# Order of the down-bias term and expert 0's combine within expert 1 of the MoE tensor-engine stream

A Trainium2 kernel in raw Bass, reviewed for correctness before it was run.

## The reference

~~~python
import math
import jax, jax.numpy as jnp
from jax import lax
import numpy as np
D_MODEL = 1024
BATCH = 1
SEQ = 256
DEPTH = 1
DEC_BATCH = 8
DEC_SEQ = 4
PAST_LEN = 2048
PAGE_SIZE = 128
D_MIX = D_MODEL
D_ATTN = D_MIX // 2
D_SSM = D_MIX - D_ATTN
HEAD_DIM = 64
N_HEADS = D_ATTN // HEAD_DIM
N_KV_HEADS = 2
GQA_GROUP = N_HEADS // N_KV_HEADS
WINDOW = 128
SSM_GROUP = 16
N_SSM_GROUPS = D_SSM // SSM_GROUP
SSM_STATE = 64
N_EXPERTS = 32
TOP_K = 4
D_FF = D_MODEL
SWIGLU_LIMIT = 7.0
SWIGLU_ALPHA = 1.702
MOE_BLOCK = 128
RMS_EPS = 1e-6
NEG_INF = -1e30
D_KV = N_KV_HEADS * HEAD_DIM
D_IN_PROJ = D_ATTN + 2 * D_KV + D_SSM
kernel_name = 'hymba_swa_sink_s5_moe_step'
def _rmsnorm(x, g):
    x32 = x.astype(jnp.float32)
    y = x32 * lax.rsqrt(jnp.mean(x32 * x32, axis=-1, keepdims=True) + RMS_EPS)
    return (y * g.astype(jnp.float32)).astype(x.dtype)
def _project(xn, w_in, q_norm_g, k_norm_g):
    b_, s_ = xn.shape[:2]
    h = xn @ w_in
    q, k, v, u = jnp.split(h, [D_ATTN, D_ATTN + D_KV, D_ATTN + 2 * D_KV], axis=-1)
    q = _rmsnorm(q.reshape(b_, s_, N_KV_HEADS, GQA_GROUP, HEAD_DIM), q_norm_g)
    k = _rmsnorm(k.reshape(b_, s_, N_KV_HEADS, HEAD_DIM), k_norm_g)
    v = v.reshape(b_, s_, N_KV_HEADS, HEAD_DIM)
    return q, k, v, u
def _sink_attention(q, k, v, mask, sinks):
    s = jnp.einsum('...qkgd,...jkd->...kgqj', q.astype(jnp.float32), k.astype(jnp.float32)) * (HEAD_DIM ** -0.5)
    s = jnp.where(mask, s, NEG_INF)
    sink = jnp.broadcast_to(sinks.astype(jnp.float32).reshape(N_KV_HEADS, GQA_GROUP, 1, 1), s.shape[:-1] + (1,))
    p = jax.nn.softmax(jnp.concatenate([s, sink], axis=-1), axis=-1)[..., :-1]
    return jnp.einsum('...kgqj,...jkd->...qkgd', p.astype(v.dtype), v)
def _band_attention(q, k, v, sinks):
    b_, s_ = q.shape[:2]
    nb = s_ // WINDOW
    qb = q.reshape(b_, nb, WINDOW, N_KV_HEADS, GQA_GROUP, HEAD_DIM)
    def with_prev(t):
        t = t.reshape(b_, nb, WINDOW, N_KV_HEADS, HEAD_DIM)
        prev = jnp.concatenate([jnp.zeros_like(t[:, :1]), t[:, :-1]], axis=1)
        return jnp.concatenate([prev, t], axis=2)
    kband, vband = with_prev(k), with_prev(v)
    blk = jnp.arange(nb)[:, None, None]
    qpos = blk * WINDOW + jnp.arange(WINDOW)[None, :, None]
    kpos = (blk - 1) * WINDOW + jnp.arange(2 * WINDOW)[None, None, :]
    mask = (kpos <= qpos) & (kpos > qpos - WINDOW) & (kpos >= 0)
    o = _sink_attention(qb, kband, vband, mask[:, None, None], sinks)
    return o.reshape(b_, s_, D_ATTN)
def _window_cache_attention(q, k, v, cache_k, cache_v, sinks):
    b_, n_new = q.shape[:2]
    n_buf = cache_k.shape[1]
    k_all = jnp.concatenate([cache_k.astype(k.dtype), k], axis=1)
    v_all = jnp.concatenate([cache_v.astype(v.dtype), v], axis=1)
    qpos = n_buf + jnp.arange(n_new)[:, None]
    kpos = jnp.arange(n_buf + n_new)[None, :]
    mask = (kpos <= qpos) & (kpos > qpos - WINDOW)
    o = _sink_attention(q, k_all, v_all, mask, sinks)
    return o.reshape(b_, n_new, D_ATTN), k_all[:, n_new:], v_all[:, n_new:]
def _s5(u, h0_re, h0_im, lam_re, lam_im, b_re, b_im, c_re, c_im, d_skip, log_dt):
    b_, s_ = u.shape[:2]
    u32 = u.astype(jnp.float32).reshape(b_, s_, N_SSM_GROUPS, SSM_GROUP)
    dt = jnp.exp(log_dt.astype(jnp.float32))[:, None]
    l_re = jnp.minimum(lam_re.astype(jnp.float32), -1e-4)
    l_im = lam_im.astype(jnp.float32)
    mag = jnp.exp(l_re * dt)
    a_re = mag * jnp.cos(l_im * dt)
    a_im = mag * jnp.sin(l_im * dt)
    den = l_re * l_re + l_im * l_im
    n_re = a_re - 1.0
    z_re = (n_re * l_re + a_im * l_im) / den
    z_im = (a_im * l_re - n_re * l_im) / den
    br, bi = b_re.astype(jnp.float32), b_im.astype(jnp.float32)
    bb_re = z_re[..., None] * br - z_im[..., None] * bi
    bb_im = z_re[..., None] * bi + z_im[..., None] * br
    bu_re = jnp.einsum('bsgh,gph->bsgp', u32, bb_re)
    bu_im = jnp.einsum('bsgh,gph->bsgp', u32, bb_im)
    h0r, h0i = h0_re.astype(jnp.float32), h0_im.astype(jnp.float32)
    bu_re = bu_re.at[:, 0].add(a_re * h0r - a_im * h0i)
    bu_im = bu_im.at[:, 0].add(a_re * h0i + a_im * h0r)
    ar = jnp.broadcast_to(a_re, bu_re.shape)
    ai = jnp.broadcast_to(a_im, bu_im.shape)
    def combine(e1, e2):
        a1r, a1i, b1r, b1i = e1
        a2r, a2i, b2r, b2i = e2
        return (a2r * a1r - a2i * a1i, a2r * a1i + a2i * a1r,
                a2r * b1r - a2i * b1i + b2r, a2r * b1i + a2i * b1r + b2i)
    _, _, h_re, h_im = lax.associative_scan(combine, (ar, ai, bu_re, bu_im), axis=1)
    y = (jnp.einsum('bsgp,ghp->bsgh', h_re, c_re.astype(jnp.float32))
         - jnp.einsum('bsgp,ghp->bsgh', h_im, c_im.astype(jnp.float32))
         + d_skip.astype(jnp.float32) * u32)
    return y.reshape(b_, s_, D_SSM), h_re[:, -1], h_im[:, -1]
def _glu(y, w_glu, b_glu):
    z = jax.nn.gelu(y) @ w_glu.astype(jnp.float32) + b_glu.astype(jnp.float32)
    a, g = jnp.split(z, 2, axis=-1)
    return a * jax.nn.sigmoid(g)
def _clamped_swiglu(h):
    x_glu = jnp.minimum(h[..., ::2], SWIGLU_LIMIT)
    x_lin = jnp.clip(h[..., 1::2], -SWIGLU_LIMIT, SWIGLU_LIMIT)
    return x_glu * jax.nn.sigmoid(SWIGLU_ALPHA * x_glu) * (x_lin + 1.0)
def _moe(x2d, w_router, b_router, w_gate_up, b_gate_up, w_down, b_down):
    t_ = x2d.shape[0]
    n_assign = t_ * TOP_K
    logits = x2d.astype(jnp.float32) @ w_router.astype(jnp.float32) + b_router.astype(jnp.float32)
    top_v, top_i = lax.top_k(logits, TOP_K)
    gates = jax.nn.softmax(top_v, axis=-1)
    flat_e = top_i.reshape(-1)
    flat_tok = jnp.arange(n_assign, dtype=jnp.int32) // TOP_K
    flat_w = gates.reshape(-1)
    order = jnp.argsort(flat_e)
    sorted_e = flat_e[order]
    counts = jnp.bincount(flat_e, length=N_EXPERTS)
    padded = ((counts + MOE_BLOCK - 1) // MOE_BLOCK) * MOE_BLOCK
    pend = jnp.cumsum(padded)
    pstart = pend - padded
    ustart = jnp.cumsum(counts) - counts
    dest = pstart[sorted_e] + (jnp.arange(n_assign) - ustart[sorted_e])
    n_rows = ((n_assign + MOE_BLOCK - 1) // MOE_BLOCK + N_EXPERTS) * MOE_BLOCK
    row_tok = jnp.zeros((n_rows,), jnp.int32).at[dest].set(flat_tok[order])
    row_w = jnp.zeros((n_rows,), jnp.float32).at[dest].set(flat_w[order])
    nb = n_rows // MOE_BLOCK
    block_start = jnp.arange(nb) * MOE_BLOCK
    block_e = jnp.minimum(jnp.sum(pend[None, :] <= block_start[:, None], axis=1), N_EXPERTS - 1)
    x_rows = x2d[row_tok].reshape(nb, MOE_BLOCK, x2d.shape[-1])
    def expert_block(args):
        xb, e = args
        h = xb @ w_gate_up[e] + b_gate_up[e]
        return _clamped_swiglu(h) @ w_down[e] + b_down[e]
    out = lax.map(expert_block, (x_rows, block_e)).reshape(n_rows, -1)
    y = jax.ops.segment_sum(out.astype(jnp.float32) * row_w[:, None], row_tok, num_segments=t_)
    return y.astype(x2d.dtype)
def _layer(x, lp, cache_k, cache_v, h0_re, h0_im):
    xn = _rmsnorm(x, lp['norm_mix_g'])
    q, k, v, u = _project(xn, lp['w_in'], lp['q_norm_g'], lp['k_norm_g'])
    if cache_k is None:
        attn = _band_attention(q, k, v, lp['attn_sinks'])
        new_k, new_v = k[:, -WINDOW:], v[:, -WINDOW:]
    else:
        attn, new_k, new_v = _window_cache_attention(q, k, v, cache_k, cache_v, lp['attn_sinks'])
    y_ssm, h_re, h_im = _s5(u, h0_re, h0_im, lp['ssm_lambda_re'], lp['ssm_lambda_im'], lp['ssm_b_re'],
                            lp['ssm_b_im'], lp['ssm_c_re'], lp['ssm_c_im'], lp['ssm_d'], lp['ssm_log_dt'])
    ssm_o = _glu(y_ssm, lp['w_glu'], lp['b_glu']).astype(x.dtype)
    merged = jnp.concatenate([_rmsnorm(attn.astype(x.dtype), lp['attn_out_norm_g']),
                              _rmsnorm(ssm_o, lp['ssm_out_norm_g'])], axis=-1)
    x = x + merged @ lp['w_out']
    xn2 = _rmsnorm(x, lp['norm_ffn_g'])
    y_ff = _moe(xn2.reshape(-1, D_MODEL), lp['w_router'], lp['b_router'], lp['w_gate_up'],
                lp['b_gate_up'], lp['w_down'], lp['b_down'])
    x = x + y_ff.reshape(x.shape)
    return x, new_k, new_v, h_re, h_im
def setup_inputs(seed: int = 0) -> dict:
    key = jax.random.key(seed)
    ks = jax.random.split(key, 40)
    f32 = jnp.float32
    win_rows = min(WINDOW, PAST_LEN)
    def nrm(k, shape, scale):
        return jax.random.normal(k, shape, f32) * scale
    def gain(k, width):
        return 1.0 + nrm(k, (DEPTH, width), 0.02)
    lam_im = jnp.broadcast_to(math.pi * jnp.arange(SSM_STATE, dtype=f32), (DEPTH, N_SSM_GROUPS, SSM_STATE))
    return {
        'x_prompt': nrm(ks[0], (BATCH, SEQ, D_MODEL), 1.0),
        'x_sample': nrm(ks[1], (DEC_BATCH, DEC_SEQ, D_MODEL), 1.0),
        'cache_k': nrm(ks[2], (DEPTH, DEC_BATCH, win_rows, N_KV_HEADS, HEAD_DIM), 1.0),
        'cache_v': nrm(ks[3], (DEPTH, DEC_BATCH, win_rows, N_KV_HEADS, HEAD_DIM), 1.0),
        'state_ssm_re': nrm(ks[4], (DEPTH, DEC_BATCH, N_SSM_GROUPS, SSM_STATE), 0.1),
        'state_ssm_im': nrm(ks[5], (DEPTH, DEC_BATCH, N_SSM_GROUPS, SSM_STATE), 0.1),
        'norm_mix_g': gain(ks[6], D_MODEL),
        'w_in': nrm(ks[7], (DEPTH, D_MODEL, D_IN_PROJ), D_MODEL ** -0.5),
        'q_norm_g': gain(ks[8], HEAD_DIM),
        'k_norm_g': gain(ks[9], HEAD_DIM),
        'attn_sinks': nrm(ks[10], (DEPTH, N_HEADS), 0.5),
        'ssm_lambda_re': -0.5 + nrm(ks[11], (DEPTH, N_SSM_GROUPS, SSM_STATE), 0.01),
        'ssm_lambda_im': lam_im + nrm(ks[12], (DEPTH, N_SSM_GROUPS, SSM_STATE), 0.01),
        'ssm_b_re': nrm(ks[13], (DEPTH, N_SSM_GROUPS, SSM_STATE, SSM_GROUP), (2 * SSM_GROUP) ** -0.5),
        'ssm_b_im': nrm(ks[14], (DEPTH, N_SSM_GROUPS, SSM_STATE, SSM_GROUP), (2 * SSM_GROUP) ** -0.5),
        'ssm_c_re': nrm(ks[15], (DEPTH, N_SSM_GROUPS, SSM_GROUP, SSM_STATE), (2 * SSM_STATE) ** -0.5),
        'ssm_c_im': nrm(ks[16], (DEPTH, N_SSM_GROUPS, SSM_GROUP, SSM_STATE), (2 * SSM_STATE) ** -0.5),
        'ssm_d': nrm(ks[17], (DEPTH, N_SSM_GROUPS, SSM_GROUP), 1.0),
        'ssm_log_dt': jax.random.uniform(ks[18], (DEPTH, N_SSM_GROUPS), f32, math.log(1e-3), math.log(1e-1)),
        'w_glu': nrm(ks[19], (DEPTH, D_SSM, 2 * D_SSM), D_SSM ** -0.5),
        'b_glu': nrm(ks[20], (DEPTH, 2 * D_SSM), 0.01),
        'attn_out_norm_g': gain(ks[21], D_ATTN),
        'ssm_out_norm_g': gain(ks[22], D_SSM),
        'w_out': nrm(ks[23], (DEPTH, D_MIX, D_MODEL), D_MIX ** -0.5),
        'norm_ffn_g': gain(ks[24], D_MODEL),
        'w_router': nrm(ks[25], (DEPTH, D_MODEL, N_EXPERTS), D_MODEL ** -0.5),
        'b_router': nrm(ks[26], (DEPTH, N_EXPERTS), 0.01),
        'w_gate_up': nrm(ks[27], (DEPTH, N_EXPERTS, D_MODEL, 2 * D_FF), D_MODEL ** -0.5),
        'b_gate_up': nrm(ks[28], (DEPTH, N_EXPERTS, 2 * D_FF), 0.01),
        'w_down': nrm(ks[29], (DEPTH, N_EXPERTS, D_FF, D_MODEL), D_FF ** -0.5),
        'b_down': nrm(ks[30], (DEPTH, N_EXPERTS, D_MODEL), 0.01),
    }
def reference(x_prompt, x_sample, cache_k, cache_v, state_ssm_re, state_ssm_im, norm_mix_g, w_in,
              q_norm_g, k_norm_g, attn_sinks, ssm_lambda_re, ssm_lambda_im, ssm_b_re, ssm_b_im,
              ssm_c_re, ssm_c_im, ssm_d, ssm_log_dt, w_glu, b_glu, attn_out_norm_g, ssm_out_norm_g,
              w_out, norm_ffn_g, w_router, b_router, w_gate_up, b_gate_up, w_down, b_down):
    xp, xs = x_prompt, x_sample
    kp_l, vp_l, rp_l, ip_l, ks_l, vs_l, rs_l, is_l = [], [], [], [], [], [], [], []
    h0 = jnp.zeros((xp.shape[0], N_SSM_GROUPS, SSM_STATE), jnp.float32)
    for layer in range(DEPTH):
        lp = dict(norm_mix_g=norm_mix_g[layer], w_in=w_in[layer], q_norm_g=q_norm_g[layer],
                  k_norm_g=k_norm_g[layer], attn_sinks=attn_sinks[layer],
                  ssm_lambda_re=ssm_lambda_re[layer], ssm_lambda_im=ssm_lambda_im[layer],
                  ssm_b_re=ssm_b_re[layer], ssm_b_im=ssm_b_im[layer], ssm_c_re=ssm_c_re[layer],
                  ssm_c_im=ssm_c_im[layer], ssm_d=ssm_d[layer], ssm_log_dt=ssm_log_dt[layer],
                  w_glu=w_glu[layer], b_glu=b_glu[layer], attn_out_norm_g=attn_out_norm_g[layer],
                  ssm_out_norm_g=ssm_out_norm_g[layer], w_out=w_out[layer], norm_ffn_g=norm_ffn_g[layer],
                  w_router=w_router[layer], b_router=b_router[layer], w_gate_up=w_gate_up[layer],
                  b_gate_up=b_gate_up[layer], w_down=w_down[layer], b_down=b_down[layer])
        xp, kp, vp, rp, ip = _layer(xp, lp, None, None, h0, h0)
        xs, ksn, vsn, rsn, isn = _layer(xs, lp, cache_k[layer], cache_v[layer],
                                        state_ssm_re[layer], state_ssm_im[layer])
        kp_l.append(kp); vp_l.append(vp); rp_l.append(rp); ip_l.append(ip)
        ks_l.append(ksn); vs_l.append(vsn); rs_l.append(rsn); is_l.append(isn)
    new_k_prompt, new_v_prompt = jnp.stack(kp_l), jnp.stack(vp_l)
    new_ssm_re_prompt, new_ssm_im_prompt = jnp.stack(rp_l), jnp.stack(ip_l)
    new_k_sample, new_v_sample = jnp.stack(ks_l), jnp.stack(vs_l)
    new_ssm_re_sample, new_ssm_im_sample = jnp.stack(rs_l), jnp.stack(is_l)
    return (xp, xs, new_k_prompt, new_v_prompt, new_ssm_re_prompt, new_ssm_im_prompt,
            new_k_sample, new_v_sample, new_ssm_re_sample, new_ssm_im_sample)
_drawn_inputs = setup_inputs
def setup_inputs(seed=0):
    import zlib
    import numpy as np
    out = dict(_drawn_inputs(seed))
    spreads = {}
    factors = {'ssm_lambda_re': 18.973, 'b_gate_up': 8.0, 'b_down': 8.0, 'attn_sinks': 7.233}
    for name, (base, spread) in spreads.items():
        noise = np.random.default_rng([zlib.crc32(name.encode()), seed]).standard_normal(out[name].shape)
        drawn = base * np.exp(spread * noise) if base else spread * noise
        out[name] = __import__('jax').numpy.asarray(drawn.astype(out[name].dtype))
    for name, factor in factors.items():
        out[name] = (out[name] * factor).astype(out[name].dtype)
    return out
~~~

## The kernel before

This version passed the check below.

Parts that the change does not touch are left out, as marked.

~~~python
import numpy as np
import concourse.bass as bass
from concourse import mybir
F32 = mybir.dt.float32
I32 = mybir.dt.int32
ALU = mybir.AluOpType
ACT = mybir.ActivationFunctionType
AX = mybir.AxisListType
P = 128
D = 1024
KT = D // P
NP, NB, NS = 256, 8, 4
NSAMP = NB * NS
T = NP + NSAMP
WIN = 128
DS = 512
CT = DS // P
HD = 64
NG, SG, SS = 32, 16, 64
ST = NG * SS // P
NE, TOPK = 32, 4
SLOTS = 64
HALF = D // 2
MT = 96
MTS = tuple((t * MT, MT) for t in range(3))
REPEATS = -(-T // SLOTS) - 1
ITEMS = T * TOPK // SLOTS
PAIRS = NE // 2
GU_SLOTS = 4
WARM = 10
GU_ROWS = KT // GU_SLOTS
FEW = 32
BODY, ROUNDS = ("few", "many", "few", "mid"), 4
LATE, LATER = ("few", "mid", "mid") * 2, 2
FIRST_BODY = 2 + len(LATE) * LATER
KINDS = ["mid"] * 2 + list(LATE) * LATER + list(BODY) * ROUNDS + ["few"] * 2
ITEM_PART = 6
WIDE = [sum(k != "few" for k in KINDS[:p]) for p in range(NE + 1)]
SLIM = [sum(k != "mid" for k in KINDS[:p]) for p in range(NE + 1)]
N_WIDE, N_SLIM = WIDE[NE], SLIM[NE]
N_MANY = KINDS.count("many")
N_FEW = KINDS.count("few")
EPS = 1e-6
NEG = -1e30
FAR = 3e38
TT = ((0, P), (P, P), (2 * P, T - 2 * P))
NPAR = ST + CT * SS
SAMPLE_KEYS = NB * WIN + NSAMP
L = 4
NC = T // L
PC = NP // L
TWO_PI = 2 * np.pi
TWO_PI_HI = 6.28125
TWO_PI_LO = float(np.float32(TWO_PI - TWO_PI_HI))
ROUND_MAGIC = 1.5 * 2.0 ** 23
LOG_EXP_SET = 6
GELU_C = float(np.sqrt(2 / np.pi))
C_GMIX, C_GFFN, C_GQ, C_GK, C_GATT, C_GSSM, C_BA, C_BG, C_D, C_SINK, C_BR = np.cumsum(
    [0, 8, 8, 1, 1, 4, 4, 4, 4, 4, 10]).tolist()
N_COLS = C_BR + NE
def build(nc, a):
# ... lines 62 to 69 left out
    GU, DN = 0, 65536
    REST = 131072
# ... lines 72 to 80 left out
    E = sb("E", [2, ST, PC], GU + 50176)
# ... lines 82 to 90 left out
    V = sb("V", [ST, 2, L + 1, 32], DN)
# ... lines 92 to 104 left out
    XG = o
# ... lines 106 to 110 left out
    QQ = o
# ... lines 112 to 119 left out
    WK = o
# ... lines 121 to 141 left out
    CTB = o
# ... lines 143 to 157 left out
    GOH_S = o
# ... lines 159 to 224 left out
    banks = nc.alloc_psum_tensor("banks", [P, 8 * 512], F32)
# ... lines 226 to 229 left out
    def S(name):
        if name not in sems:
            sems[name] = nc.alloc_semaphore(name)
        return sems[name]
    x_in = [S(f"x_in{h}") for h in range(2)]
    for n in ("par_in cols_in b_in ones_in const_in c_in mask_in cache_in wglu_in wout_in "
# ... lines 236 to 251 left out
              "goh_s_ready g_turned_s gT_s_ready "
              "goh_ready g_turned gT_ready comb_done acc_done "
              "list_ready pos_item_ready "
              "dve_order act_order").split():
# ... lines 256 to 270 left out
    SCORES = [("p0", 0), ("p1", 0), ("p1", 1), ("s", 0), ("s", 1), ("n", 0)]
    SCORE_BANKS = ((4, 7), (5, 6))
    TURNS = [("p0", 0, 0), ("p0", 1, 0), ("p1", 0, 0), ("p1", 0, 1), ("p1", 1, 0), ("p1", 1, 1),
# ... lines 274 to 370 left out
    LAST_PARTS = ((0, 3, False), (2, 1, True), (1, 2, True), (3, 0, True))
# ... lines 372 to 396 left out
    VALUES_AT = (4, 7, 5)
    @block.sync
    def _(sp):
# ... lines 400 to 475 left out
        for k, c in enumerate((0, 2, 1, 3)):
            sp.wait_ge(S("acc_done"), items * 4 + (4 * NE + (4 if k else 2)))
            if k % 2:
                sp.wait_ge(S("tail_done"), (k + 1) // 2)
# ... lines 480 to 482 left out
    def _(pe):
# ... lines 484 to 511 left out
        SUM_BANK = (7, 4, 7, 4, 7)
# ... lines 513 to 769 left out
        XB = (0, 1, 2, 3, 6, 7)
# ... lines 771 to 797 left out
        for s in range(3):
            last = mm(pb[0][:, 0:NE], ones[0:MT, :], sel[0:MT, s], s == 0, s == 2)
        last.then_inc(S("pos_ready"), 1)
        def first_gather():
            pe.wait_ge(S("oh_ready"), 1)
            for part in range(2):
                for t in range(3):
                    for h in range(2):
                        if part == 0:
                            pe.wait_ge(S("xtok_ready"), 2 * t + h + 1)
                        f = h * HALF + part * 2 * P
                        last = mm(pb[5 - part][SLOTS * h:SLOTS * h + SLOTS, 0:2 * P], oh[0:MT, t],
                                  x_tok[t][0:MT, f:f + 2 * P], t == 0, t == 2, tile_position=(0, SLOTS * h))
                last.then_inc(S("first_half" if part == 0 else "gathered"), 1)
        def turn_first():
            for part in range(2):
                pe.wait_ge(S("first_copied" if part == 0 else "gath_ready"), 1)
                for c in (2 * part, 2 * part + 1):
                    last = pe.transpose(pb[6 + part][:, (c % 2) * P:(c % 2 + 1) * P], gath[:, c * P:(c + 1) * P], ident[:])
                last.then_inc(S("first_half" if part == 0 else "xe_turned"), 1)
        def gather(g):
            pe.wait_ge(S("oh_ready"), g + 1)
            for t in range(3):
                for h in range(2):
                    last = mm(pb[5][SLOTS * h:SLOTS * h + SLOTS, :], oh[0:MT, t], x_tok[t][0:MT, h * HALF:(h + 1) * HALF],
                              t == 0, t == 2, tile_position=(0, SLOTS * h))
            last.then_inc(S("gathered"), 1)
        def gather_s(g):
            pe.wait_ge(S("oh_s_ready"), g + 1)
            for t in range(3):
                for q in range(4):
                    last = mm(pb[7][FEW * q:FEW * q + FEW, 0:2 * P], oh_s[0:MT, t], x_tok[t][0:MT, q * 2 * P:(q + 1) * 2 * P],
                              t == 0, t == 2, tile_position=(0, FEW * q))
            last.then_inc(S("gather_s"), 1)
        def turn_gathered(g):
            pe.wait_ge(S("gath_ready"), g + 1)
            for c in range(4):
                last = pe.transpose(pb[6][:, c * P:(c + 1) * P], gath[:, c * P:(c + 1) * P], ident[:])
            last.then_inc(S("xe_turned"), 1)
        def turn_gathered_s(g):
            pe.wait_ge(S("copied_s"), g * 2 + 1)
            for c in range(2):
                last = pe.transpose(pb[7][:, (2 + c) * P:(3 + c) * P], gath_s[:, c * P:(c + 1) * P], ident[:])
            last.then_inc(S("gather_s"), 1)
        def gate_up(p, w, s, kind, chunks):
            if isinstance(p, int) and p == 0 and chunks[0] in (0, 2):
                if chunks[0] == 0:
                    pe.wait_ge(S("first_copied"), 2)
                else:
                    pe.wait_ge(S("xe_ready"), 1)
            elif chunks[0] == 0:
                if kind != "few":
                    pe.wait_ge(S("xe_ready"), w + 1)
                if kind != "mid":
                    pe.wait_ge(S("copied_s"), s * 2 + 2)
            for k in chunks:
                slot, i = gu_ring[k // GU_ROWS], k % GU_ROWS
                early = isinstance(p, int) and p == 1 and k >= KT - GU_ROWS
                if i == 0 and early:
                    pe.wait_ge(S("late_in"), 144)
                elif i == 0:
                    pe.wait_ge(gu_in[k // GU_ROWS], gu_filled(p, k // GU_ROWS))
                if kind != "few":
                    for part in range(2):
                        for h in range(2):
                            f = part * D + h * HALF
                            rows = slot[:, i, f:f + HALF]
                            if early:
                                rows = early_row[:, f:f + HALF] if i == 0 else early_parts[2 * part + h][:]
                            last = mm(pb[part][SLOTS * h:SLOTS * h + SLOTS, :], xe[:, k % 4, k // 4],
                                      rows, k == 0, k == KT - 1, tile_position=(0, SLOTS * h))
                        if k == KT - 1 and part == 0:
                            last.then_inc(S("g_acc"), 1)
                if kind != "mid":
                    for q in range(4):
                        last = mm(pb[5][FEW * q:FEW * q + FEW, :], xe_s[:, k % 2, k // 2],
                                  slot[:, i, q * HALF:(q + 1) * HALF], k == 0, k == KT - 1, tile_position=(0, FEW * q))
                last.then_inc(S("gu_used"), 1)
        def hidden_cols(ap, m):
            return ap.rearrange("p (k n i) -> p k i n", k=2, i=2)[:, m % 2, m // 2]
        def turn_hidden(w):
            for part, copied in enumerate(("g_copied", "l_copied")):
                pe.wait_ge(S(copied), w + 1)
                for c in range(4):
                    last = pe.transpose(pb[2 + part][:, c * P:(c + 1) * P], hidden_cols(raw[:, part], c), ident[:])
                last.then_inc(S("h_turned"), 1)
        def turn_hidden_s(s):
            pe.wait_ge(S("raw_s_ready"), s + 1)
            for c in range(4):
                last = pe.transpose(pb[0][:, c * P:(c + 1) * P], hidden_cols(raw_s[:], c), ident[:])
            last.then_inc(S("h_turned_s"), 1)
        def residual(part):
            c, banks_at, _ = part
            for h in range(2):
                mm(pair[banks_at][:, 512 * h:512 * h + T], ident[:], xT[:, c + 4 * h], True, False)
        def combine_last():
            s = N_SLIM - 1
            pe.wait_ge(S("gT_s_ready"), s + 1)
            pe.wait_ge(S("ye_s_ready"), s + 1)
            for c, banks_at, added in LAST_PARTS:
                for h in range(2):
                    q = 2 * h + c // 2
                    rows = slice(FEW * q, FEW * q + FEW)
                    last = mm(pair[banks_at][:, 512 * h:512 * h + T], ye_s[rows, (c % 2) * P:(c % 2 + 1) * P], gT_s[rows],
                              not added, True, tile_position=(FEW * q, 0))
                last.then_inc(S("comb_done"), 1)
        def down(w, s, kind, after, s_after, j, fill, between=None):
            def wide_part(c):
                if c == 0:
                    pe.wait_ge(S("h_ready"), w + 1)
                if c % 2 == 0:
                    pe.wait_ge(dn_in[2 * j + c // 2], dn_filled(fill))
                for kk in range(2):
                    f = 2 * c + kk
                    for h in range(2):
                        last = mm(pb[4][SLOTS * h:SLOTS * h + SLOTS, :], hT[:, f % 4, f // 4],
                                  dn_ring[2 * j + f // 4][:, f % 4, h * HALF:(h + 1) * HALF], f == 0, f == KT - 1,
                                  tile_position=(0, SLOTS * h))
                return last
            def slim_part(c):
                if c == 0:
                    if after in ("few", "many"):
                        pe.wait_ge(S("copied_s"), s_after * 2 + 2)
                    pe.wait_ge(S("h_s_ready"), s + 1)
                if after is None and c == 3:
                    pe.wait_ge(S("dn_last"), 16)
                if kind == "few" and c % 2 == 0:
                    pe.wait_ge(dn_in[2 * j + c // 2], dn_filled(fill))
                for kk in range(2):
                    f = 2 * c + kk
                    for q in range(4):
                        last = mm(pb[7][FEW * q:FEW * q + FEW, 0:2 * P], hT_s[:, f % 4, f // 4],
                                  dn_ring[2 * j + f // 4][:, f % 4, q * 2 * P:(q + 1) * 2 * P], f == 0, f == KT - 1,
                                  tile_position=(0, FEW * q))
                return last
            if kind == "many":
                wide_part(0)
                for c in range(4):
                    if c < 3:
                        wide_part(c + 1)
                    slim_part(c).then_inc(S("dn_used"), 1)
            else:
                for c in range(4):
                    (wide_part if kind == "mid" else slim_part)(c).then_inc(S("dn_used"), 1)
                    if after is None and c == 1:
                        residual(LAST_PARTS[3])
                    if between:
                        between(c)
        def turn_gates(b):
            pe.wait_ge(S("goh_ready"), b + 1)
            for t in range(3):
                last = pe.transpose(pb[7][:, t * MT:(t + 1) * MT], goh[0:MT, t], ident[0:MT, 0:MT])
            last.then_inc(S("g_turned"), 1)
        def turn_gates_s(s):
            pe.wait_ge(S("goh_s_ready"), s + 1)
            for t in range(3):
                last = pe.transpose(pb[6][:, t * MT:(t + 1) * MT], goh_s[0:MT, t], ident[0:MT, 0:MT])
            last.then_inc(S("g_turned_s"), 1)
        def combine(p, w, s, kind, halves=(0, 1)):
            if kind != "few" and halves[0] == 0:
                pe.wait_ge(S("gT_ready"), w + 2)
                pe.wait_ge(S("ye_ready"), w + 1)
            if kind != "mid" and halves[0] == 0:
                pe.wait_ge(S("gT_s_ready"), s + 1)
                pe.wait_ge(S("ye_s_ready"), s + 1)
            for half in halves:
                if half and kind != "mid":
                    pe.wait_ge(S("acc_done"), p * 4 + 2)
                if kind != "few":
                    for n in range(2):
                        c = 2 * n + half
                        if half and kind == "mid":
                            pe.wait_ge(S("acc_done"), p * 4 + (n + 1))
                        for h in range(2):
                            rows = slice(SLOTS * h, SLOTS * h + SLOTS)
                            last = mm(pb[(2, 6)[n] + h][:, 0:T], ye[rows, c * P:(c + 1) * P], gT[rows], True, kind == "mid")
                        if kind == "mid":
                            last.then_inc(S("comb_done"), 1)
                if kind != "mid":
                    for n in range(2):
                        for q in (n, n + 2):
                            rows = slice(FEW * q, FEW * q + FEW)
                            last = mm(pb[(2, 6)[n] + q // 2][:, 0:T], ye_s[rows, half * P:(half + 1) * P], gT_s[rows],
                                      kind == "few", True, tile_position=(FEW * q, 0))
                        last.then_inc(S("comb_done"), 1)
        def gate_bias(halves):
            pe.wait_ge(S("gT_ready"), 1)
            pe.wait_ge(S("bias_ready"), 2)
            for i in halves:
                for n in range(2):
                    pe.wait_ge(S("acc_done"), 4 + n + 1 if i else 4)
                    for h in range(2):
                        q = 2 * h + n
                        rows = slice(NE * q, NE * q + NE)
                        last = mm(pb[(2, 6)[n] + h][:, 0:T], bdnT[rows, i * P:(i + 1) * P], gT_s[rows], True, True,
                                  tile_position=(NE * q, 0))
                    last.then_inc(S("comb_done"), 1)
        def expert_0():
            def turn_next(c):
                if c == 1:
                    turn_gathered(1)
                    turn_gates(0)
            gate_up(0, 0, 0, "mid", range(0, 2))
            gate_up(0, 0, 0, "mid", range(2, 8))
            turn_hidden(0)
            gather(1)
            down(0, 0, "mid", "mid", 0, 0, 1, turn_next)
        def expert_1():
            def bias(c):
                if c == 0:
                    pe.wait_ge(S("copied_s"), 2)
                if c % 2 == 0:
                    gate_bias((c // 2,))
            gate_up(1, 1, 0, "mid", range(0, 2))
            pe.wait_ge(S("gT_ready"), 1)
            turn_gates(1)
            gate_up(1, 1, 0, "mid", range(2, 4))
            combine(0, 0, 0, "mid", (0,))
            gate_up(1, 1, 0, "mid", range(4, 6))
            combine(0, 0, 0, "mid", (1,))
            gate_up(1, 1, 0, "mid", range(6, 8))
            pe.wait_ge(S("acc_done"), 3)
            turn_hidden(1)
            pe.wait_ge(S("acc_done"), 4)
            gather_s(0)
            turn_gathered_s(0)
            down(1, 0, "mid", "few", 0, 1, 1, bias)
            pe.wait_ge(S("acc_done"), 8)
        def expert(p, w, s, kind, before, after, j, fill):
            w_before, s_before = w - (before != "few"), s - (before != "mid")
            w_after, s_after = w + (kind != "few"), s + (kind != "mid")
            gate_up(p, w, s, kind, range(0, 2))
            if before == "many":
                pe.wait_ge(S("ye_s_ready"), s_before + 1)
            if before != "few":
                turn_gates(w)
            if before != "mid":
                turn_gates_s(s_before)
            second = 7 if kind == "few" else 6
            gate_up(p, w, s, kind, range(2, 4))
            for half, rows in enumerate((range(4, second), range(second, 8))):
                combine(p, w_before, s_before, before, (half,))
                gate_up(p, w, s, kind, rows)
            if kind != "few":
                pe.wait_ge(S("acc_done"), p * 4 + 3)
                turn_hidden(w)
            if kind != "mid":
                turn_hidden_s(s)
            pe.wait_ge(S("acc_done"), p * 4 + 4)
            if after in ("mid", "many"):
                gather(w_after)
            if after in ("few", "many"):
                gather_s(s_after)
            if after in ("mid", "many"):
                turn_gathered(w_after)
            if after in ("few", "many"):
                turn_gathered_s(s_after)
            if after is None:
                turn_gates_s(s)
                residual(LAST_PARTS[1])
                residual(LAST_PARTS[2])
            down(w, s, kind, after, s_after, j, fill)
        first_gather()
        turn_first()
        expert_0()
        expert_1()
        with pe.Fori(0, LATER) as i:
            for k in range(6):
                p = 2 + k
                expert(i * 6 + p, i * (WIDE[p + 6] - WIDE[p]) + WIDE[p], i * (SLIM[p + 6] - SLIM[p]) + SLIM[p],
                       KINDS[p], KINDS[p - 1], KINDS[p + 1], k % 2, i * 3 + (p // 2 + 1))
        with pe.Fori(0, ROUNDS) as i:
            for k in range(4):
                p = FIRST_BODY + k
                expert(i * 4 + p, i * (WIDE[p + 4] - WIDE[p]) + WIDE[p], i * (SLIM[p + 4] - SLIM[p]) + SLIM[p],
                       BODY[k], BODY[k - 1], BODY[(k + 1) % 4], k % 2, i * 2 + (p // 2 + 1))
        expert(NE - 2, N_WIDE, N_SLIM - 2, "few", "mid", "few", 0, PAIRS)
        expert(NE - 1, N_WIDE, N_SLIM - 1, "few", "few", None, 1, PAIRS)
        combine_last()
        pe.wait_ge(S("list_ready"), 1)
        n = pe.alloc_register("pe_items")
        pe.reg_load(n, flag[0:1, 0:1])
        with pe.If_cmp(n, 0, "IS_GT"):
            pe.wait_ge(S("acc_done"), 4 * (NE + 1))
            pe.wait_ge(S("tail_done"), 2)
            gather(N_WIDE)
            turn_gathered(N_WIDE)
            with pe.Fori(0, n) as j:
                gate_up(j + NE, j + N_WIDE, N_SLIM, "mid", range(8))
                pe.wait_ge(S("acc_done"), j * 4 + 4 * (NE + 1))
                turn_hidden(j + N_WIDE)
                gather(j + (N_WIDE + 1))
                turn_gathered(j + (N_WIDE + 1))
                down(j + N_WIDE, N_SLIM, "mid", "mid", N_SLIM, 0, j + (PAIRS + 1))
                turn_gates(j + (N_WIDE + 1))
                pe.wait_ge(S("xe_ready"), j + (N_WIDE + 2))
                combine(j + (NE + 1), j + N_WIDE, N_SLIM, "mid")
    @block.scalar
    def _(act):
        A = nc.scalar.activation
        for dst, src, s in ((cols, "cols", "cols_in"), (par, "par", "par_in"), (ones, "ones", "ones_in")):
            act.dma_start(dst[:], a[src]).then_inc(S(s), 16)
        def load_log_exp():
            nc.scalar.add_instruction(mybir.InstLoadActFuncSet(name=nc.get_next_instruction_name(),
                                                               act_func_set_id=LOG_EXP_SET, ins=[], outs=[]))
        load_log_exp()
        act.wait_ge(S("par_in"), 16)
        A(par_t[0][:], par[:, 2], ACT.Exp).then_inc(S("par_act"), 1)
        act.wait_ge(S("cols_in"), 16)
        act.wait_ge(x_in[1], 16)
        for k in range(4, KT):
            A(xg[:, k], xT[:, k], ACT.Copy, scale=col(C_GMIX + k)).then_inc(S("xg_half"), 1)
        act.wait_ge(S("par_dve"), 1)
        A(par_t[2][:], par_t[1][:], ACT.Exp).then_inc(S("par_act"), 1)
        A(par_t[10][:], par[:, 0], ACT.Square).then_inc(S("par_act"), 1)
        A(par[:, 2], par[:, 1], ACT.Square).then_inc(S("par_act"), 1)
        def square_rows(rows):
            for k in rows:
                act.wait_ge(x_in[k // 4], 16)
                A(xsq[:, k], xT[:, k], ACT.Square).then_inc(S("xsq_ready"), 1)
        square_rows(range(0, 3))
        act.wait_ge(S("par_dve"), 2)
        A(par_t[5][:], par_t[3][:], ACT.Sin).then_inc(S("par_act"), 1)
        A(par_t[6][:], par_t[4][:], ACT.Sin).then_inc(S("par_act"), 1)
        square_rows(range(3, KT))
        def rsqrt(dst, src, tmp, waits, signal):
            for s, v in waits:
                act.wait_ge(S(s), v)
            ordered(act, "act", A(tmp, src, ACT.Ln))
            A(dst, tmp, ACT.Exp, scale=-0.5).then_inc(S(signal), 1)
        load_log_exp()
        act.wait_ge(S("sum_ready"), 1)
        A(sumT[:], pb[4][:, 0:T], ACT.Copy).then_inc(S("r2sum_ready"), 1)
        act.wait_ge(S("c_in"), 32)
        HALVES = [(slice(HD * h, HD * h + HD), slice(SG * h, SG * h + SG)) for h in range(2)]
        act.wait_ge(S("cleared"), 2)
        A(V[:, :, 0, 0], cT[:, 0], ACT.Copy).then_inc(S("v_zero_ready"), 1)
        A(V[:, :, 1, 0], cT[:, 1], ACT.Copy, scale=-1.0).then_inc(S("v_zero_ready"), 1)
        for x, sign in ((0, 1.0), (1, -1.0)):
            for rows, c in HALVES:
                A(v16[0][rows, :, x], cT[rows, x, :, c], ACT.Copy, scale=sign).then_inc(S("v_zero_ready"), 1)
        def place_power(d):
            act.wait_ge(S("v_power"), d + 1)
            for rows, c in HALVES:
                A(V[rows, :, :, d + 1, c], v16[(d + 1) % 2][rows], ACT.Copy).then_inc(S("v_zero_ready"), 1)
        def scan_factors():
            act.wait_ge(S("b_in"), 17)
            act.wait_ge(S("const_in"), 96)
            act.wait_ge(S("mag4_ready"), 1)
            for t in range(ST):
                if t == 8:
                    rsqrt(r_mix[:], ms[:], r_mix[:], [("ms_ready", 1)], "r_mix_ready")
                last = A(r_scan[:, t], wide(scan_pat[:, 0:T:L], 1, 2), ACT.Copy, scale=mag4[:, t:t + 1])
            last.then_inc(S("r_scan_ready"), 1)
        scan_factors()
        def place_inputs(j):
            act.wait_ge(S("un_ready"), CT)
            rows = slice(32 * j, 32 * j + 32)
            for tau in range(L):
                A(U4[32 * tau:32 * tau + 32, j], uN[rows, :, tau], ACT.Copy).then_inc(S("u_ready"), 1)
        for i in range(5):
            act.wait_ge(S("proj_done"), i + 1)
            bank = pb[5 + i % 2][:, 0:T]
            if i:
                act.wait_ge(S("qk_sum"), i)
            A(qsq[:], bank, ACT.Square).then_inc(S("sq_ready"), 1)
            A(qT[:, i] if i < 4 else kT[:], bank, ACT.Copy, scale=col(C_GQ if i < 4 else C_GK)).then_inc(
                S("proj_free"), 1)
            if i < 4:
                place_inputs(i)
                if i:
                    place_power(i - 1)
        for heads in (slice(0, CT), slice(CT, CT + 1)):
            rsqrt(vv[:, heads], vv[:, heads], vv[:, heads], [("vs_ready", heads.stop)], "rq_ready")
        place_power(3)
        def place_b(x):
            act.wait_ge(S("bt_turned"), x + 1)
            if x == 0:
                act.wait_ge(S("cleared"), 3)
            for h in range(2):
                A(bT[SS * h:SS * h + SS, x].rearrange("p q (j h c) -> p h (q j) c", h=2, c=SG)[:, h],
                  pb[1 + x][0:SS].rearrange("p (j h c) -> p h j c", h=2, c=SG)[:, h], ACT.Copy).then_inc(S("bt_ready"), 1)
        place_b(0)
        act.wait_ge(S("bias_turned"), 1)
        A(b_gu[:], pb[0][:], ACT.Copy).then_inc(S("bias_ready"), 1)
        act.wait_ge(S("qk_ready"), 1)
        A(q_s[:].rearrange("p (i q) -> p i q", i=CT), qT[:, :, NP:T], ACT.Copy).then_inc(S("qs_ready"), 1)
        act.wait_ge(S("v_turned"), 3)
        for t, (f, n) in enumerate(TT):
            A(v_tok[0:n, t], pb[3][0:n, t * P:(t + 1) * P], ACT.Copy).then_inc(S("v_tok_ready"), 1)
        place_b(1)
        def softmax_part(n):
            if n == 0:
                pieces = [(s_p0[:, i], i) for i in range(8)]
            elif n == 1:
                pieces = [(s_p1[:, i], 8 + i) for i in range(8)]
            else:
                pieces = [(s_s[:, n - 2], 14 + n)]
            act.wait_ge(S("neg_ready"), 1 if n < 2 else 2)
            for k, (ap, i) in enumerate(pieces):
                last = A(ap, ap, ACT.Exp, bias=st_neg[:, i:i + 1], accum_out=st_sum[:, i:i + 1])
            last.then_inc(S("exp_done"), 1)
        def weights(n):
            if n == 0:
                pieces = [(s_p0[:, i], i) for i in range(8)]
            elif n == 1:
                pieces = [(s_p1[:, i], 8 + i) for i in range(8)]
            else:
                pieces = [(s_s[:, n - 2], 14 + n)]
            act.wait_ge(S("sum_inv"), min(n, 2) + 1)
            for ap, i in pieces:
                last = A(ap, ap, ACT.Copy, scale=st_sum[:, i:i + 1])
            last.then_inc(S("p_ready"), 1)
        def sink_part(cols_of):
            A(st_snk[:, cols_of], st_snk[:, cols_of], ACT.Exp).then_inc(S("exp_done"), 1)
        def place_weights(n):
            act.wait_ge(S("pt_turned"), n + 1)
# ... lines 1215 to 1258 left out
        for c in range(CT):
            act.wait_ge(S("glu_done"), 2 * c + 1)
            if c >= 2:
                act.wait_ge(S("s_ready"), c - 1)
            A(v_glu(0, c), pb[(2 * c) % 4][:, 0:T], ACT.Identity, scale=0.5, bias=col(C_BA + c)).then_inc(S("ga_ready"), 1)
            act.wait_ge(S("glu_done"), 2 * c + 2)
            A(v_glu(1, c), pb[(2 * c + 1) % 4][:, 0:T], ACT.Tanh, scale=0.25, bias=col(C_BG + c)).then_inc(S("th_glu"), 1)
            if c:
                act.wait_ge(S("s_ready"), c)
# ... lines 1268 to 1284 left out
        XB = (0, 1, 2, 3, 6, 7)
# ... lines 1286 to 1305 left out
        def act_gates(b, to=gT):
            act.wait_ge(S("g_turned"), b + 1)
            A(to[:], pb[7][:, 0:T], ACT.Copy).then_inc(S("gT_ready"), 1)
        def act_gate(e):
            act.wait_ge(S("g_acc"), e + 1)
# ... lines 1311 to 1335 left out
        def act_expert(p, w, s, kind, before, after):
            w_after, s_after = w + (kind != "few"), s + (kind != "mid")
            if before not in ("bias", "few"):
                act_gates(w)
            if before not in ("bias", "mid"):
                act_gates_s(s - 1)
            if before == "bias":
                act.wait_ge(S("order_ready"), 1)
            if kind != "few":
# ... lines 1345 to 1359 left out
            if after in ("few", "many"):
                act_turned_s(s_after)
            if before == "bias":
                act_gates(0, gT_s)
            if after is None:
# ... lines 1365 to 1372 left out
        A(xe[:, 0:2].rearrange("p c h s -> p (c h s)"), pb[6][:, 0:2 * P], ACT.Copy).then_inc(S("first_copied"), 1)
        act_expert(0, 0, 0, KINDS[0], "bias", KINDS[1])
        act_expert(1, 1, 0, KINDS[1], KINDS[0], KINDS[2])
        with act.Fori(0, LATER) as i:
# ... lines 1377 to 1405 left out
    def _(dve):
        X = nc.vector
# ... lines 1408 to 1741 left out
        M = slice(0, MT)
# ... lines 1743 to 1747 left out
        dve.wait_ge(S("rt_ready"), 1)
        bias = cols[M, C_BR:C_BR + NE]
        for t in range(3):
            last = X.scalar_tensor_tensor(out=lg[M, t, 0:NE], in0=pb[5][M, t * NE:(t + 1) * NE], scalar=rt[M, t:t + 1], in1=bias,
                                          op0=ALU.mult, op1=ALU.add)
        link(last)
# ... lines 1754 to 1764 left out
        Q = pos[M, :, 0:NE]
# ... lines 1766 to 1790 left out
        def hidden(p, w, s, x):
# ... lines 1792 to 1794 left out
            for part, dst in enumerate((hg, hl)):
                bias = b_gu[:, bass.ds(x * 16 + 8 * part, 8)].rearrange("p (h c) -> p c h", h=2)
                dve.wait_ge(S("h_turned"), w * 2 + (part + 1))
                X.tensor_tensor(dst[:], pb[2 + part].rearrange("p (c h s) -> p c h s", c=4, h=2), wide(bias, 3, SLOTS),
                                ALU.add).then_inc(S("h_step"), 1)
            dve.wait_ge(S("h_step"), at + 1)
# ... lines 1801 to 1811 left out
        def hidden_s(s, passes, x):
# ... lines 1813 to 1815 left out
            for part, dst in enumerate((hg_s, hl_s)):
                bias = b_gu[:, bass.ds(x * 16 + 8 * part, 8)].rearrange("p (h c) -> p c h", h=2)
                X.tensor_tensor(dst[:], four_rows[:, :, part], wide(bias, 3, FEW), ALU.add).then_inc(S("h_step"), 1)
            dve.wait_ge(S("h_step"), at + 1)
            X.tensor_scalar(hg_s[:], hg_s[:], 7.0, None, ALU.min).then_inc(S("hg_s_ready"), 1)
# ... lines 1821 to 1830 left out
        def accumulate(b):
            for n, c in enumerate((0, 2, 1, 3)):
                two = xT[:, c::4]
                dve.wait_ge(S("comb_done"), b * 4 + (n + 1))
                X.tensor_tensor(two, two, pair[(1, 3)[n % 2]].rearrange("p (h f) -> p h f", h=2)[:, :, 0:T],
                                ALU.add).then_inc(S("acc_done"), 1)
        def slots_of(c):
            return pos[M, :, bass.ds(c, 1)]
# ... lines 1839 to 1892 left out
        def expert(p, w, s, kind, before, after, x):
            x_before, x_now, x_after = x
            w_after, s_after = w + (kind != "few"), s + (kind != "mid")
            if before != "bias":
                if before != "few":
                    gated(slots_of(x_before), bass.ds(x_before, 1), w)
# ... lines 1899 to 1914 left out
        dve.wait_ge(S("order_ready"), 1)
        expert(0, 0, 0, KINDS[0], "bias", KINDS[1], (0, 0, 1))
        expert(1, 1, 0, KINDS[1], KINDS[0], KINDS[2], (0, 1, expert_at(0, 2)))
        def expert_alone(p):
# ... lines 1919 to 1948 left out
        two, summed = last_pair(*LAST_PARTS[0][:2])
        X.tensor_tensor(two, two, summed, ALU.add).then_inc(S("acc_done"), 2)
        dve.wait_ge(S("comb_done"), 4 * NE + 3)
        two, summed = last_pair(*LAST_PARTS[2][:2])
        X.tensor_copy(two, summed).then_inc(S("acc_done"), 2)
        dve.reg_load(n, flag[0:1, 0:1])
        with dve.If_cmp(n, 0, "IS_GT"):
            dve.wait_ge(S("tail_done"), 2)
            with dve.Fori(0, n) as j:
# ... lines 1958 to 1960 left out
                y = dve.snap(y_reg, min_val=0, max_val=NE - 1)
                dve.wait_ge(S("acc_done"), j * 4 + 4 * (NE + 1))
                X.tensor_copy(pos_item[M], pos_next[M]).then_inc(S("pos_item_ready"), 1)
                dve.wait_ge(S("pos_item_ready"), j * 2 + 1)
# ... lines 1965 to 1971 left out
    def _(pool):
        G = nc.gpsimd
# ... lines 1974 to 1985 left out
INPUTS = ("xT cols w_in par b_raw c_re c_im h0 cacheK cacheV w_glu w_out w_r b_gu b_dn w_gu w_dn "
          "ident ones block_ones tri scan_pat iota mask_p mask_s entries").split()
OUTPUTS = {"y": (P, KT, T), "new_k": (P, T - P), "new_v": (P, T - P), "roll_k": (P, NB, WIN - NS),
           "roll_v": (WIN - NS, NB, P), "h_last": (P, ST, 2, NB + 1)}
def constants():
# ... lines 1991 to 1994 left out
    key_at = np.concatenate([np.tile(np.arange(WIN), NB), WIN + np.tile(np.arange(NS), NB)])
    row_b, row_s = np.tile(q // NS, 4)[:, None], np.tile(q % NS, 4)[:, None]
# ... lines 1997 to 2001 left out
    return {
        "ident": np.eye(P, dtype=f), "ones": np.ones((P, P), f),
        "block_ones": (i[:, None] // HD == i // HD).astype(f), "tri": (i[:, None] < i).astype(f),
        "scan_pat": np.tile(first, (P, 1)), "iota": np.tile(np.arange(P, dtype=f), (P, 1)),
        "mask_p": np.where(np.concatenate([i > i[:, None], i <= i[:, None]], 1), 0, out).astype(f),
        "entries": np.tile(np.stack([np.tile(np.arange(NE), REPEATS),
# ... lines 2008 to 2012 left out
def layout(x):
# ... lines 2014 to 2039 left out
    out = {
        "xT": tokens.T.reshape(KT, P, T).transpose(1, 0, 2),
        "cols": np.concatenate([
            columns(x["norm_mix_g"][0], KT), columns(x["norm_ffn_g"][0], KT), np.tile(x["q_norm_g"][0], 2)[:, None],
            np.tile(x["k_norm_g"][0], 2)[:, None], columns(x["attn_out_norm_g"][0][heads], CT),
# ... lines 2045 to 2063 left out
def kernel(**inputs):
# ... lines 2065 to 2069 left out
    a = {k: nc.dram_tensor(k + "_dram", data[k].shape, F32, kind="ExternalInput").ap() for k in INPUTS}
    for k, shape in OUTPUTS.items():
        a[k] = nc.dram_tensor(k + "_dram", shape, F32, kind="ExternalOutput").ap()
# ... lines 2073 to 2086 left out
~~~

## The change

The change swaps two contributions that the tensor engine makes while it runs expert 1. The down-projection bias term, which needs only the turned gates and the bias table, moves up between the gate/up chunks. Expert 0's combine, which needs expert 0's output and its own turned gates, moves into expert 1's down projection. The wait values on `acc_done` are renumbered to match, so the vector engine still sees four `comb_done` steps for each of the two contributions, and the combine has longer to wait for its operands.

~~~diff
--- before.py
+++ after.py
@@ -984,9 +984,10 @@
             pe.wait_ge(S("gT_ready"), 1)
             pe.wait_ge(S("bias_ready"), 2)
             for i in halves:
                 for n in range(2):
-                    pe.wait_ge(S("acc_done"), 4 + n + 1 if i else 4)
+                    if i:
+                        pe.wait_ge(S("acc_done"), n + 1)
                     for h in range(2):
                         q = 2 * h + n
                         rows = slice(NE * q, NE * q + NE)
                         last = mm(pb[(2, 6)[n] + h][:, 0:T], bdnT[rows, i * P:(i + 1) * P], gT_s[rows], True, True,
@@ -1002,27 +1003,28 @@
             turn_hidden(0)
             gather(1)
             down(0, 0, "mid", "mid", 0, 0, 1, turn_next)
         def expert_1():
-            def bias(c):
-                if c == 0:
+            def combine_first(c):
+                if c == 1:
                     pe.wait_ge(S("copied_s"), 2)
-                if c % 2 == 0:
-                    gate_bias((c // 2,))
+                if c in (1, 2):
+                    combine(1, 0, 0, "mid", (c - 1,))
             gate_up(1, 1, 0, "mid", range(0, 2))
             pe.wait_ge(S("gT_ready"), 1)
             turn_gates(1)
             gate_up(1, 1, 0, "mid", range(2, 4))
-            combine(0, 0, 0, "mid", (0,))
+            gate_bias((0,))
             gate_up(1, 1, 0, "mid", range(4, 6))
-            combine(0, 0, 0, "mid", (1,))
+            gate_bias((1,))
             gate_up(1, 1, 0, "mid", range(6, 8))
             pe.wait_ge(S("acc_done"), 3)
             turn_hidden(1)
             pe.wait_ge(S("acc_done"), 4)
+            pe.wait_ge(S("gT_ready"), 2)
             gather_s(0)
             turn_gathered_s(0)
-            down(1, 0, "mid", "few", 0, 1, 1, bias)
+            down(1, 0, "mid", "few", 0, 1, 1, combine_first)
             pe.wait_ge(S("acc_done"), 8)
         def expert(p, w, s, kind, before, after, j, fill):
             w_before, s_before = w - (before != "few"), s - (before != "mid")
             w_after, s_after = w + (kind != "few"), s + (kind != "mid")
~~~

## The check

The check is the build for the chip, then a run in the instruction-level simulator with its race detector on. The run must end, and the outputs must be finite and agree with the reference within bounds. The ways it can end:

A. it passes
B. a data race: two accesses to the same memory (SBUF, PSUM or DRAM) that nothing orders, a PSUM bank conflict among them
C. a semaphore race: a wait that different increments can meet, or an increment or clear that is not ordered with a wait and can change what the wait sees
D. deadlock or hang: instructions wait on each other for ever, whether the build finds the cycle, the simulator stops, or the run times out
E. NaN or inf turns up in an output or on the way
F. wrong values: finite, but they differ from the reference by more than the check allows
G. a read of memory that was never written or still holds another tile's data, or an access out of bounds
H. the build refuses the kernel: no space, an operand or instruction that the hardware rules do not allow, or a check of the builder such as low-precision accumulation
I. the chip stops the program with an error

## The review, before the run

**Counts.** `gate_bias` and a "mid" `combine` each signal `comb_done` twice per half. Both run the pairs in the order (2,3), (6,7). `accumulate(0)` now adds the bias and `accumulate(1)` adds expert 0, into the same columns `c = 0, 2, 1, 3`. Only the order of the sum changes.

The second half of the bias waits for `acc_done` 1 and 2. `combine(1, 0, 0, "mid", (1,))` waits for 5 and 6. `turn_hidden(1)` waits for 3, the slim gather for 4, and the end of the expert for 8. No value exceeds what earlier work on the tensor engine lets the vector engine reach.

**Operands.**
- `gT_s` holds the all-expert gates. It is ready at `gT_ready` 1, and the next slim gates overwrite it only in later experts.
- `gT` for expert 0 is read after `gT_ready` 2 (`w + 2` with `w = 0`). It is rewritten only after `turn_gates(2)`, which follows in tensor order.
- `ye` of expert 0 is now read between down chunks 1 and 3. Expert 1's `ye` comes from bank 4, which is complete only after chunk 3, so the tensor engine's order protects the read.
- `bdnT` is still guarded by `bias_ready` 2. Its second producer is not shown, which leaves a small risk of deadlock now that the wait comes earlier.

**Banks in the moved combine.** Banks 2 and 3 are free because `wide_part(0)` waits for `h_ready` 2. Banks 6 and 7 follow `acc_done` 4, and the slim gather's use of bank 7 is closed by `copied_s` 2 at chunk 1.

**Banks in the moved bias.**
- Banks 2 and 3 last held expert 0's turned hidden values. `down(0, ...)` waited for `h_ready` 1, so they are free.
- Bank 6 held the turned gather for expert 1. `gate_up(1, ...)` waited for `xe_ready` 2, so it is free.
- Bank 7 is not closed, and it deserves the least trust.

**Bank 7 step by step.** The tensor engine waits for `gT_ready` 1, then `turn_gates(1)` transposes into `pb[7][:, t * MT:(t + 1) * MT]`, columns 0 to 287, and signals `g_turned` 2. The scalar engine's `act_gates(1)` waits for that and copies `pb[7][:, 0:T]` to `gT`. Only then does `gT_ready` become 2.

Meanwhile the tensor engine runs `gate_up(1, 1, 0, "mid", range(2, 4))`. Its only wait is on the weight semaphore `gu_in[1]`. It then enters `gate_bias((0,))`. That waits for `gT_ready` 1, already met, and `bias_ready` 2, which is about the bias tables. With `i = 0` the new `if i:` skips the `acc_done` wait.

For `n = 1, h = 1` the output is `pb[(2, 6)[n] + h][:, 0:T]`, which is bank 7, columns 0 to 287. Nothing shown makes this write wait for the scalar engine's read of the same words.

In the old order `combine(0, 0, 0, "mid", (0,))` stood here and began with `pe.wait_ge(S("gT_ready"), w + 2)`, a wait for 2. The change puts a wait for 2 before `gather_s(0)`, which is after both bias halves have already written bank 7.

The eight matmuls between probably give the copy time to finish, so the values may well come out right. Elapsed time is not an order, though. The Trainium skill's PSUM page asks for semaphore guards by bank and quadrant between engines, and a race detector should report this pair.

**Other.** Shapes, tile positions and start flags are unchanged. Nothing new is allocated, and no read precedes its first write.

Chances: A 8%, B 84%, C 1%, D 4%, E 0.5%, F 1.5%, G 0.5%, H 0.5%, I 0%.

Forecast: B

## The result

The version failed with a data race.

~~~text
PsumBankConflict: PSUM bank conflict (core 0): PE WRITE(banks) and the earlier Activation READ(banks) both use PSUM bank 7, partitions 0-31, and nothing orders them: the earlier instruction is Activation instruction #221 and engine PE is only synchronized with Activation instructions through #219. Two engines may not access one 2048-byte PSUM bank within the same 32-partition quadrant at the same time, reads included and whether or not their bytes overlap (here partitions 0-127 on Activation and 0-127 on PE): the bank is one single-ported RAM per partition and the hardware does not arbitrate. On trn2 the NEFF runs to completion and NRT reports TRAINIUM_NC_ERROR_TYPE_PSUM_COLLISION (NRT_EXEC_COMPLETED_WITH_ERR, code 1004), a colliding read can return corrupted data and a colliding Activation or DVE write is mostly dropped; measured for every pairing of a PE write, an Activation read or write and a DVE read or write in one block, clean across quadrants and across banks. Order the two with a semaphore wait, or put them on different banks. (neuron-cc's scheduler fences such pairs, in a pass concourse does not run; Tile serializes the accesses to each PSUM bank.)
Prior Instruction I-3773 : ACT Activation wait:S[g_turned]>=2 out=[dt.float32@gT_164_set:[[288, 128], [1, 288]]] in=[dt.float32@banks_set+3584:[[4096, 128], [1, 288]], 0, 1, 0] func=ActivationFunctionType.Copy  update:S[gT_ready]++1
Current Instruction I-1548 :  PE Matmult out=[dt.float32@banks_set+3584:[[4096, 128], [1, 288]]] in=[dt.float32@gT_s_119_set+27648:[[288, 32], [1, 288]], dt.float32@bdnT_205_set+24576:[[256, 32], [1, 128]]] start_tensor_calc=True stop_tensor_calc=True tile_size=(32, 128) tile_position=(96, 0)  update:S[comb_done]++1
~~~

## The repair

A later version passed the same check. Against the failing version:

~~~diff
--- before.py
+++ after.py
@@ -1007,26 +1007,26 @@
             def combine_first(c):
                 if c == 1:
                     pe.wait_ge(S("copied_s"), 2)
                 if c in (1, 2):
                     combine(1, 0, 0, "mid", (c - 1,))
             gate_up(1, 1, 0, "mid", range(0, 2))
             pe.wait_ge(S("gT_ready"), 1)
             turn_gates(1)
             gate_up(1, 1, 0, "mid", range(2, 4))
+            pe.wait_ge(S("gT_ready"), 2)
             gate_bias((0,))
             gate_up(1, 1, 0, "mid", range(4, 6))
             gate_bias((1,))
             gate_up(1, 1, 0, "mid", range(6, 8))
             pe.wait_ge(S("acc_done"), 3)
             turn_hidden(1)
             pe.wait_ge(S("acc_done"), 4)
-            pe.wait_ge(S("gT_ready"), 2)
             gather_s(0)
             turn_gathered_s(0)
             down(1, 0, "mid", "few", 0, 1, 1, combine_first)
             pe.wait_ge(S("acc_done"), 8)
         def expert(p, w, s, kind, before, after, j, fill):
             w_before, s_before = w - (before != "few"), s - (before != "mid")
             w_after, s_after = w + (kind != "few"), s + (kind != "mid")
             gate_up(p, w, s, kind, range(0, 2))
             if before == "many":
~~~

## Which parts matter

Each of these was run through the same check:

- only the part of the repair at lines 1016 to 1016 (from `gate_bias((0,))`) of the failing version: passed the check
- only the part of the repair at lines 1023 to 1023 (from `pe.wait_ge(S("gT_ready"), 2)`) of the failing version: failed with a data race, as before

## Why

**The fault.** Bank 7 is handed from the scalar engine's gate copy to the down-bias matmul with no wait between them.

In `expert_1` the tensor engine goes through these steps:

1. `pe.wait_ge(S("gT_ready"), 1)` is met once the first gate copy, `act_gates(0, gT_s)`, has finished.
2. `turn_gates(1)` transposes into `pb[7]`, columns 0 to 287, and raises `g_turned` to 2.
3. `gate_up(1, 1, 0, "mid", range(2, 4))` runs eight matmuls into banks 0 and 1. Its only wait is on `gu_in[1]`, a weight semaphore.
4. `gate_bias((0,))` waits for `gT_ready` 1 and `bias_ready` 2. With `i = 0` the new `if i:` skips the `acc_done` wait. At `n = 1, h = 1` it writes `pb[(2, 6)[n] + h][:, 0:T]`, which is bank 7.

On the other engine, `act_gates(1)` waits for `g_turned` 2, copies `pb[7][:, 0:T]` to `gT` and raises `gT_ready` to 2. The tensor engine first waits for that 2 just before `gather_s(0)`, after both bias halves.

**How the message fits.** The prior instruction is a scalar-engine Copy with `wait:S[g_turned]>=2` and `update:S[gT_ready]++1`. It reads `banks` at offset 3584 = 7 × 512, which is `act_gates(1)`.

The current matmul reads `gT_s` at 27648 = 96 × 288 and `bdnT` at 24576 = 96 × 256, with `tile_position=(96, 0)`. Row 96 means `q = 3`, hence `h = 1, n = 1`. The zero column offset in `bdnT` means `i = 0`. It is the last matmul of the first bias half.

The tool says the tensor engine is synchronized with the scalar engine only through #219, while the copy is #221. The message calls the read the earlier access, so the objection is to the missing order and not to a wrong value seen in that run.

**How the change caused it.** Before, `combine(0, 0, 0, "mid", (0,))` stood at this place. It begins with `pe.wait_ge(S("gT_ready"), w + 2)`, a wait for 2. That wait guarded its operand `gT`, and it also guarded bank 7. `gate_bias` came later in the tensor engine's program and inherited that order. Once the two traded places, the wait moved away with the combine. The bias reads `gT_s` and not `gT`, so its own operand wait of 1 does not cover the copy.

**The repair.** The cure is the added `pe.wait_ge(S("gT_ready"), 2)` before `gate_bias((0,))`. That part alone passed the check. It is a true cure: the increment sits on the copy itself, so reaching 2 means the scalar engine has finished reading bank 7.

Removing the later `pe.wait_ge(S("gT_ready"), 2)` before `gather_s(0)` has nothing to do with the cure. That part alone failed with a data race as before. Once the earlier wait is there, the later one is already met. `combine(1, 0, 0, "mid", (0,))` also carries its own wait for 2.

Skipping `acc_done` at `i = 0` is not the fault, since the repair keeps it. The bias is now the first contribution, so judging by the counts the old wait for 4 would have nothing to meet it here (not run).

**Not settled.** Which scalar instruction #219 is cannot be told from the printed lines. Nothing measures how much slack the matmuls in between, eight of gate/up and three of the bias, leave the copy.

## On a chip

Yes, if timing lets the two overlap: the Trainium skill's PSUM page says that a tensor-engine write and a scalar-engine read in one bank and quadrant are not arbitrated, end with status 1004 and can corrupt the read, here the gates copied to `gT`. By the code, a scalar engine that is late enough would copy the bias product in place of the gates. Whether the matmuls in between hide this on a given run is not shown.

## The review in hindsight

The review was right in letter, bank and instruction pair. The deciding step was to list the last user of each bank that the moved bias writes, and to find banks 2, 3 and 6 closed by a wait while bank 7 was not.

It then asked what used to guard that place: "In the old order `combine(0, 0, 0, "mid", (0,))` stood here and began with `pe.wait_ge(S("gT_ready"), w + 2)`, a wait for 2." Together with the new wait for 2 standing after both bias halves, that settles the case from the code alone. It also named `n = 1, h = 1`, which the tool's offsets confirm.

It kept likely timing apart from order ("Elapsed time is not an order, though"), which matches a report that calls the scalar engine's read the earlier access. The small risk it left on `bias_ready` is closed by the repaired version passing.

## What to carry to other kernels

When two pieces of work trade places in one engine's program, list the waits that the departing piece carried and ask what else stood behind them. A wait written for an operand may also be the only thing that frees a PSUM bank for whatever follows. For each bank that the moved piece writes, name the last reader on another engine and the wait that covers it, even when the moved piece does not read that reader's result.
